# Prologue rework: two PSUM banks for the adaLN modulation rows, finer interleaving with the x transposes, and first-slot weight split and rope tables moved between engines

A Trainium2 kernel in raw Bass, reviewed for correctness before it was run.

## The reference

~~~python
import math
import jax, jax.numpy as jnp
from jax import lax
import numpy as np
D_MODEL = 1024
BATCH = 1
SEQ = 1024
DEPTH = 1
ATT_HEADS = 16
ATT_KV_HEADS = 4
ATT_HEAD_DIM = D_MODEL // ATT_HEADS
ATT_WIDTH = ATT_HEADS * ATT_HEAD_DIM
ATT_KV_WIDTH = ATT_KV_HEADS * ATT_HEAD_DIM
WINDOW = 128
BLOCK = WINDOW
ROPE_THETA = 10000.0
M_HEADS = 4
M_HEAD_DIM = D_MODEL // M_HEADS
M_WIDTH = M_HEADS * M_HEAD_DIM
M_CHUNK = 64
CONV_WIDTH = 4
EPS = 1e-6
POS_OFFSET_MAX = 1024
IN_SPLITS = (ATT_WIDTH, ATT_KV_WIDTH, ATT_KV_WIDTH, ATT_WIDTH,
             M_WIDTH, M_WIDTH, M_WIDTH, M_WIDTH, M_WIDTH,
             M_HEADS, M_HEADS,
             D_MODEL, D_MODEL)
IN_WIDTH = sum(IN_SPLITS)
kernel_name = 'hybrid_swa_sink_mlstm_gated_adaln'
def rmsnorm(x, w):
    x32 = x.astype(jnp.float32)
    y = x32 * lax.rsqrt(jnp.mean(x32 * x32, axis=-1, keepdims=True) + EPS)
    return (y * w.astype(jnp.float32)).astype(x.dtype)
def rope(x, positions):
    hd = x.shape[-1]
    inv_freq = ROPE_THETA ** (-jnp.arange(0, hd, 2, dtype=jnp.float32) / hd)
    ang = positions.astype(jnp.float32)[..., None] * inv_freq
    cos = jnp.cos(ang)[:, :, None, :]
    sin = jnp.sin(ang)[:, :, None, :]
    x32 = x.astype(jnp.float32)
    x1, x2 = jnp.split(x32, 2, axis=-1)
    out = jnp.concatenate([x1 * cos - x2 * sin, x2 * cos + x1 * sin], axis=-1)
    return out.astype(x.dtype)
def sliding_window_attention(q, k, v, sinks):
    B, S, Hq, hd = q.shape
    Hkv = k.shape[2]
    G = Hq // Hkv
    NB = S // BLOCK
    qb = q.reshape(B, NB, BLOCK, Hkv, G, hd)
    kb = k.reshape(B, NB, BLOCK, Hkv, hd)
    vb = v.reshape(B, NB, BLOCK, Hkv, hd)
    pad = ((0, 0), (1, 0), (0, 0), (0, 0), (0, 0))
    kk = jnp.concatenate([jnp.pad(kb, pad)[:, :-1], kb], axis=2)
    vv = jnp.concatenate([jnp.pad(vb, pad)[:, :-1], vb], axis=2)
    scores = jnp.einsum('bnqhgd,bnkhd->bnhgqk', qb, kk).astype(jnp.float32) * (hd ** -0.5)
    q_in = BLOCK + jnp.arange(BLOCK)
    k_in = jnp.arange(2 * BLOCK)
    rel = q_in[:, None] - k_in[None, :]
    band = (rel >= 0) & (rel < WINDOW)
    key_abs = jnp.arange(NB)[:, None] * BLOCK - BLOCK + k_in[None, :]
    mask = band[None] & (key_abs >= 0)[:, None, :]
    scores = jnp.where(mask[None, :, None, None], scores, -jnp.inf)
    sink = sinks.astype(jnp.float32).reshape(1, 1, Hkv, G, 1, 1)
    mx = jnp.maximum(scores.max(axis=-1, keepdims=True), sink)
    p = jnp.exp(scores - mx)
    probs = p / (p.sum(axis=-1, keepdims=True) + jnp.exp(sink - mx))
    out = jnp.einsum('bnhgqk,bnkhd->bnqhgd', probs.astype(v.dtype), vv)
    return out.reshape(B, S, Hq * hd)
def causal_conv(x, w):
    S = x.shape[1]
    xp = jnp.pad(x, ((0, 0), (CONV_WIDTH - 1, 0), (0, 0)))
    return sum(w[j] * xp[:, j:j + S] for j in range(CONV_WIDTH))
def mlstm_chunkwise(q, k, v, i_pre, logf):
    B, S, H, d = q.shape
    L = M_CHUNK
    NC = S // L
    def chunks(t):
        return t.astype(jnp.float32).reshape(B, NC, L, H, d).transpose(1, 0, 3, 2, 4)
    def gchunks(t):
        return t.astype(jnp.float32).reshape(B, NC, L, H).transpose(1, 0, 3, 2)
    causal = jnp.tril(jnp.ones((L, L), dtype=bool))
    def step(carry, inp):
        C, n, m = carry
        qc, kc, vc, ic, fc = inp
        b = jnp.cumsum(fc, axis=-1)
        log_d = jnp.where(causal, b[..., :, None] - b[..., None, :] + ic[..., None, :], -jnp.inf)
        log_inter = b + m[..., None]
        m_t = jnp.maximum(log_inter, log_d.max(axis=-1))
        w_inter = jnp.exp(log_inter - m_t)
        s = jnp.einsum('bhtd,bhsd->bhts', qc, kc) * jnp.exp(log_d - m_t[..., None])
        num = w_inter[..., None] * jnp.einsum('bhtk,bhkv->bhtv', qc, C) + jnp.einsum('bhts,bhsv->bhtv', s, vc)
        nq = w_inter * jnp.einsum('bhtk,bhk->bht', qc, n) + s.sum(axis=-1)
        h = num / jnp.maximum(jnp.abs(nq), jnp.exp(-m_t))[..., None]
        b_last = b[..., -1]
        log_w = b_last[..., None] - b + ic
        m_new = jnp.maximum(b_last + m, log_w.max(axis=-1))
        decay = jnp.exp(b_last + m - m_new)
        w = jnp.exp(log_w - m_new[..., None])
        C_new = decay[..., None, None] * C + jnp.einsum('bhs,bhsk,bhsv->bhkv', w, kc, vc)
        n_new = decay[..., None] * n + jnp.einsum('bhs,bhsk->bhk', w, kc)
        return (C_new, n_new, m_new), h
    init = (jnp.zeros((B, H, d, d), jnp.float32), jnp.zeros((B, H, d), jnp.float32), jnp.zeros((B, H), jnp.float32))
    _, hs = lax.scan(step, init, (chunks(q), chunks(k), chunks(v), gchunks(i_pre), gchunks(logf)))
    return hs.transpose(1, 0, 3, 2, 4).reshape(B, S, H, d)
def setup_inputs(seed: int = 0) -> dict:
    key = jax.random.key(seed)
    ks = jax.random.split(key, 20)
    D = D_MODEL
    nrm = lambda k, shape, fan_in: jax.random.normal(k, shape, jnp.float32) * (fan_in ** -0.5)
    x = jax.random.normal(ks[0], (BATCH, SEQ, D), jnp.float32)
    c = jax.random.normal(ks[1], (BATCH, D), jnp.float32)
    offset = jax.random.randint(ks[2], (BATCH, 1), 0, POS_OFFSET_MAX, dtype=jnp.int32)
    positions = (offset + jnp.arange(SEQ, dtype=jnp.int32)[None, :]).astype(jnp.int32)
    w_ada = nrm(ks[3], (DEPTH, D, 3 * D), D)
    b_ada = 0.01 * jax.random.normal(ks[4], (DEPTH, 3 * D), jnp.float32)
    norm_w = 1.0 + 0.02 * jax.random.normal(ks[5], (DEPTH, D), jnp.float32)
    w_in = nrm(ks[6], (DEPTH, D, IN_WIDTH), D)
    b_i = 0.1 * jax.random.normal(ks[7], (DEPTH, M_HEADS), jnp.float32)
    b_f = jnp.linspace(3.0, 6.0, M_HEADS, dtype=jnp.float32)[None, :] + 0.1 * jax.random.normal(ks[8], (DEPTH, M_HEADS), jnp.float32)
    b_if = jnp.concatenate([b_i, b_f], axis=-1)
    att_sinks = 0.5 * jax.random.normal(ks[9], (DEPTH, ATT_HEADS), jnp.float32)
    conv_q = nrm(ks[10], (DEPTH, CONV_WIDTH, M_WIDTH), CONV_WIDTH)
    conv_k = nrm(ks[11], (DEPTH, CONV_WIDTH, M_WIDTH), CONV_WIDTH)
    m_norm_w = 1.0 + 0.02 * jax.random.normal(ks[12], (DEPTH, M_WIDTH), jnp.float32)
    w_att_branch = nrm(ks[13], (DEPTH, ATT_WIDTH, D), ATT_WIDTH)
    w_m_branch = nrm(ks[14], (DEPTH, M_WIDTH, D), M_WIDTH)
    w_out = nrm(ks[15], (DEPTH, D, D), D)
    final_norm_w = 1.0 + 0.02 * jax.random.normal(ks[16], (D,), jnp.float32)
    return {'x': x, 'c': c, 'positions': positions, 'w_ada': w_ada, 'b_ada': b_ada, 'norm_w': norm_w,
            'w_in': w_in, 'b_if': b_if, 'att_sinks': att_sinks, 'conv_q': conv_q, 'conv_k': conv_k,
            'm_norm_w': m_norm_w, 'w_att_branch': w_att_branch, 'w_m_branch': w_m_branch,
            'w_out': w_out, 'final_norm_w': final_norm_w}
def reference(x, c, positions, w_ada, b_ada, norm_w, w_in, b_if, att_sinks, conv_q, conv_k,
              m_norm_w, w_att_branch, w_m_branch, w_out, final_norm_w):
    B, S, _ = x.shape
    split_idx = np.cumsum(IN_SPLITS)[:-1].tolist()
    for l in range(DEPTH):
        mod = jax.nn.silu(c) @ w_ada[l] + b_ada[l]
        shift, scale, gate = jnp.split(mod, 3, axis=-1)
        h = rmsnorm(x, norm_w[l]) * (1.0 + scale[:, None, :]) + shift[:, None, :]
        proj = h @ w_in[l]
        aq, ak, av, az, mq, mk, mv, mo, mz, mi, mf, ga, gm = jnp.split(proj, split_idx, axis=-1)
        aq = rope(aq.reshape(B, S, ATT_HEADS, ATT_HEAD_DIM), positions)
        ak = rope(ak.reshape(B, S, ATT_KV_HEADS, ATT_HEAD_DIM), positions)
        av = av.reshape(B, S, ATT_KV_HEADS, ATT_HEAD_DIM)
        att = sliding_window_attention(aq, ak, av, att_sinks[l])
        y_att = (att * jax.nn.silu(az)) @ w_att_branch[l]
        mq = jax.nn.silu(causal_conv(mq, conv_q[l])).reshape(B, S, M_HEADS, M_HEAD_DIM)
        mk = (jax.nn.silu(causal_conv(mk, conv_k[l])) * (M_HEAD_DIM ** -0.5)).reshape(B, S, M_HEADS, M_HEAD_DIM)
        mv = mv.reshape(B, S, M_HEADS, M_HEAD_DIM)
        b_i, b_f = jnp.split(b_if[l], 2)
        i_pre = (mi + b_i).astype(jnp.float32)
        logf = jax.nn.log_sigmoid((mf + b_f).astype(jnp.float32))
        hm = mlstm_chunkwise(mq, mk, mv, i_pre, logf)
        hm = hm * lax.rsqrt(jnp.mean(hm * hm, axis=-1, keepdims=True) + EPS)
        hm = (hm.reshape(B, S, M_WIDTH) * m_norm_w[l].astype(jnp.float32)).astype(x.dtype)
        hm = hm * jax.nn.sigmoid(mo)
        y_m = (hm * jax.nn.silu(mz)) @ w_m_branch[l]
        merged = jax.nn.sigmoid(ga) * y_att + jax.nn.sigmoid(gm) * y_m
        x = x + gate[:, None, :] * (merged @ w_out[l])
    return rmsnorm(x, final_norm_w)
_drawn_inputs = setup_inputs
def setup_inputs(seed=0):
    import zlib
    import numpy as np
    out = dict(_drawn_inputs(seed))
    spreads = {}
    factors = {'b_ada': 8.0,
     'norm_w': 7.333,
     'att_sinks': 200.0,
     'conv_q': 2.944,
     'conv_k': 2.836,
     'm_norm_w': 130.304,
     'final_norm_w': 24.875}
    for name, (base, spread) in spreads.items():
        noise = np.random.default_rng([zlib.crc32(name.encode()), seed]).standard_normal(out[name].shape)
        drawn = base * np.exp(spread * noise) if base else spread * noise
        out[name] = __import__('jax').numpy.asarray(drawn.astype(out[name].dtype))
    for name, factor in factors.items():
        out[name] = (out[name] * factor).astype(out[name].dtype)
    return out
~~~

## The kernel before

This version passed the check below.

Parts that the change does not touch are left out, as marked.

~~~python
from contextlib import ExitStack
import numpy as np
import concourse.bass as bass
from concourse import mybir
F32 = mybir.dt.float32
F32R = mybir.dt.float32r
BF16 = mybir.dt.bfloat16
I32 = mybir.dt.int32
ALU = mybir.AluOpType
ACT = mybir.ActivationFunctionType
AX = mybir.AxisListType
P = 128
D = 1024
S = 1024
KT = D // P
NB = S // P
HALF = 512
HD = 64
KVH = 4
MH = 4
MD = 256
MV = MD + 1
CW = 4
EPS = 1e-6
NEG = -1e30
ATT_SCALE = HD ** -0.5
K_SCALE = MD ** -0.5
(AQ, AK, AV, AZ, MQ, MK, MVC, MO, MZ, MI, MF, GA, GM) = np.cumsum(
    [0, 1024, 256, 256, 1024, 1024, 1024, 1024, 1024, 1024, 4, 4, 1024]).tolist()
V_C, V_NW, V_SH, V_SC, V_CQ, V_CK, V_MN, V_N = 0, 8, 16, 24, 32, 64, 96, 104
TWO_PI = 6.283185307179586
PI_A = 6.25
PI_B = 0.033203125
PI_C = TWO_PI - PI_A - PI_B
PI_C1 = float(np.float32(round(PI_C * 2 ** 24) / 2 ** 24))
PI_C2 = PI_C - PI_C1
PI_TOP = 3.1415925
SLOT_USES = {"A": (4,) * 5, "B": (4, 4, 4, 4, 0), "C": (8,) * 5,
             "D1": (2, 2, 2, 0, 2), "D2": (2, 2, 2, 0, 2), "E": (1, 1, 1, 1, 0), "E2": (1, 1, 1, 1, 0)}
SLOT_DMAS = {"A": (4, 3, 8, 4, 4), "B": (4, 4, 4, 4, 0), "C": (8,) * 5,
             "D1": (2, 2, 2, 0, 2), "D2": (2, 2, 2, 0, 2), "E": (1, 1, 1, 1, 0), "E2": (1, 1, 1, 1, 0)}
D_SLOTS = (0, 1, 2, 4)
FIRST = 4
BANK_USES = {"A": 24, "B": 16, "C": 48, "D1": 8, "D2": 8, "E": 8}
def before(table, phase, slot=None):
    total = 0
    for name, n in table.items():
        if name == phase:
            return total
        total += n if slot is None else n[slot]
C_UNITS = [("mq", 0), ("mq", 1), ("mq", 2), ("mq", 3), ("mk", 0), ("mk", 1), ("mk", 2), ("mk", 3)]
for _u in range(NB):
    if _u % 2 == 0:
        C_UNITS.append(("mz", _u // 2))
    C_UNITS.append(("mv", _u))
C_UNITS += [("mo", 0), ("mo", 1), ("mo", 2), ("mo", 3)]
C_LOADS = [(MQ, 0, 0), (MQ + P, 1, 0), (MK, 2, 0), (MK + P, 3, 0), (MZ, 4, 0),
           (MVC, 0, 1), (MVC + P, 1, 1), (MZ + P, 2, 1), (MO, 3, 1), (MO + P, 4, 1)]
PAIRS = KT // 2
FIRST_COLS = 3 * P + 2 * MH
GATE_PAD = 4 * KT * 2 * MH
DB = P + 1
C_SLOT = {"mq0": (0, 0), "mq1": (1, 0), "mk0": (2, 0), "mk1": (3, 0), "mz0": (4, 0), "mz1": (2, 1),
          "mo0": (3, 1), "mo1": (4, 1)}
C_MASK_AFTER = 2
def build(nc, x, c, positions, w_ada, b_ada, norm_w, w_in, b_if, att_sinks, conv_q, conv_k,
          m_norm_w, w_att, w_m, w_out, final_norm_w, inv_freq, out, row_pack, merged_dram):
    with ExitStack() as ctx:
        counters = []
        def sb(name, shape, dt=F32):
            return ctx.enter_context(nc.sbuf_tensor(name, shape, dt))
        def sem(name):
            return ctx.enter_context(nc.semaphore(name))
        def counter(name, start=1):
            s = sem(name)
            counters.append((s, start))
# ... lines 77 to 128 left out
        HT, RAW = 0, 2 * K32
        WHI = RAW + 5 * 4096 + GATE_PAD
        WLO = WHI + 5 * 4096 + GATE_PAD
        YO = WLO + 5 * 4096
        SCR = YO + K32
        X = SCR + K32
# ... lines 135 to 212 left out
        pp = ctx.enter_context(nc.psum_tensor("pp", [P, 8, HALF], F32))
# ... lines 214 to 276 left out
        def prob_parts(i, m):
            return 15 * i + max(2 * m - 1, 0)
        def window(part):
            return pp[:, 3:5, :].rearrange("p b (a o k) -> p (b a) o k", a=2, o=2)[:, :, part, :]
        def out_parts(n):
# ... lines 282 to 292 left out
        merged_v = merged_dram.rearrange("(k p) t -> p k t", p=P)
        block = ctx.enter_context(nc.Block())
        @block.sync
        def _(sp):
            sp.dma_start(pos_i[:, :], positions.rearrange("(n p) -> n p", p=P)).then_inc(pos_loaded, 16)
            sp.dma_start(freq[:, :], inv_freq[None, :].broadcast_to([P, HD // 2])).then_inc(pos_loaded, 16)
            for n in range(4):
                sp.dma_start(x_in[:, 2 * n:2 * n + 2, :], x_v[:, 2 * n:2 * n + 2, :]).then_inc(x_loaded[n], 16)
            def load_mod(f):
                for part in range(2):
                    k = slice(part * KT // 2, (part + 1) * KT // 2)
                    for a in range(2):
                        src = w_ada_v[:, k, a * D + f * 2 * P:a * D + (f + 1) * 2 * P]
                        sp.dma_start(w_mod[f][a][:, k, :], src).then_inc(mod_loaded[2 * f + part], 16)
            load_mod(0)
            sp.dma_start(gate_raw[:, :, :], w_in_v[:, :, MI:MI + 8]).then_inc(gate_w_loaded, 16)
            load_mod(1)
            load_mod(2)
            load_mod(3)
            sp.dma_start(raw_q[:, :, :, :], w_in_v[:, :, AQ:AQ + 2 * P].rearrange("p k (s c) -> p k s c", s=2)).then_inc(slot_loaded[0], 16)
            sp.dma_start(raw[:, 2, :, 0:HD], w_in_v[:, :, AK:AK + HD]).then_inc(slot_loaded[2], 16)
            sp.dma_start(raw[:, 2, :, HD:P], w_in_v[:, :, AV:AV + HD]).then_inc(slot_loaded[2], 16)
            sp.dma_start(bias_if[:, :], b_if[None, :].broadcast_to([P, 2 * MH])).then_inc(small_loaded, 16)
            sp.dma_start(sink[:, :], att_sinks[None, :].broadcast_to([P, 16])).then_inc(small_loaded, 16)
            def load(src, s, uses):
                after(sp, slot_split[s], uses)
                sp.dma_start(raw[:, s, :, :], src).then_inc(slot_loaded[s], 16)
            sp.wait_ge(mod_rows_full, PAIRS)
            for s in range(3, 5):
                load(w_in_v[:, :, AZ + (s - 3) * P:AZ + (s - 2) * P], s, use("A", s, 0))
            after(sp, slot_split[1], use("A", 1, 1))
            with sp.Fori(1, KVH, 1) as i:
                for s in range(2):
                    src = w_in_v[:, :, bass.ds(sp.snap(AQ + s * P + i * 256), P)]
                    load(src, s, use("A", s, 0) + i)
                src_k = w_in_v[:, :, bass.ds(sp.snap(AK + i * HD), HD)]
                src_v = w_in_v[:, :, bass.ds(sp.snap(AV + i * HD), HD)]
                after(sp, slot_split[2], use("A", 2, 0) + i)
                sp.dma_start(raw[:, 2, :, 0:HD], src_k).then_inc(slot_loaded[2], 16)
                sp.dma_start(raw[:, 2, :, HD:P], src_v).then_inc(slot_loaded[2], 16)
                for s in range(3, 5):
                    src = w_in_v[:, :, bass.ds(sp.snap(AZ + (s - 3) * P + i * 256), P)]
                    load(src, s, use("A", s, 0) + i)
            with sp.Fori(0, 4, 1) as i:
                for k in range(2):
                    src = w_in_v[:, :, bass.ds(sp.snap(GA + k * P + i * 256), P)]
                    src_w = w_att_v[:, :, bass.ds(sp.snap(k * P + i * 256), P)]
                    after(sp, slot_split[2 * k + 1], use("B", 2 * k + 1, 0) + i)
                    sp.dma_start(raw[:, 2 * k, :, :], src).then_inc(slot_loaded[2 * k], 16)
                    sp.dma_start(raw[:, 2 * k + 1, :, :], src_w).then_inc(slot_loaded[2 * k + 1], 16)
            with sp.Fori(0, MH, 1) as i:
                for n, (col, s, k) in enumerate(C_LOADS):
# ... lines 345 to 377 left out
        def _(pool):
            pool.memset(ident[:, :], 0.0).then_inc(consts_zeroed, 1)
            pool.memset(ones[:, :], 1.0).then_inc(consts_zeroed, 1)
            pool.wait_ge(consts_zeroed, 2)
            pool.affine_select(out=ident[:, :], in_=ident[:, :], compare_op=ALU.not_equal, fill=1.0, base=0,
                               pattern=[[-1, P]], channel_multiplier=1).then_inc(consts_ready, 1)
            pool.memset(neg_half[:, :], -0.5).then_inc(consts_zeroed, 1)
            pool.memset(mod_row[:, :], 0.0).then_inc(consts_zeroed, 1)
            for s, start in counters:
                pool.nop().then_inc(s, start)
# ... lines 388 to 400 left out
            def split(s, uses, loads, hi=None, lo=None):
# ... lines 402 to 404 left out
                lo = w_lo[:, s, :, :] if lo is None else lo
                pool.wait_ge(slot_loaded[s], 16 * loads)
                parts = [slice(q * KT // 4, (q + 1) * KT // 4) for q in range(4)]
                for q in parts:
                    ins = pool.tensor_tensor(hi[:, q, :], raw[:, s, q, :], one[:, q, :], ALU.mult)
                ins.then_inc(slot_hi[s], 1)
                after(pool, slot_hi[s], uses + 1)
                for q in parts:
                    ins = pool.tensor_tensor(lo[:, q, :], raw[:, s, q, :], hi[:, q, :].bitcast(F32), ALU.subtract)
                ins.then_inc(slot_split[s], 1)
            def loads(phase, s, n):
                return before(SLOT_DMAS, phase, s) + n
            pool.wait_ge(gate_w_loaded, 16)
            g0 = 3 * P
            pool.tensor_tensor(w0_hi[:, :, g0:], gate_raw[:, :, :], ones[:, 0:1, None].broadcast_to([P, KT, 2 * MH]),
                               ALU.mult).then_inc(gate_w_split, 1)
            pool.wait_ge(gate_w_split, 1)
            pool.tensor_tensor(w0_lo[:, :, g0:], gate_raw[:, :, :], w0_hi[:, :, g0:].bitcast(F32), ALU.subtract).then_inc(gate_w_split, 1)
            for s in range(2):
                after(pool, slot_hi[s], use("A", s, 1))
                c = slice(s * P, (s + 1) * P)
                for q in range(4):
                    part = slice(q * KT // 4, (q + 1) * KT // 4)
                    ins = pool.tensor_tensor(w0_lo[:, part, c], raw_q[:, part, s, :], w0_hi[:, part, c].bitcast(F32), ALU.subtract)
                ins.then_inc(slot_split[s], 1)
            pool.wait_ge(mod_rows_full, PAIRS)
            pool.wait_ge(h_lo_ready, KT)
            for s in range(3, 5):
                split(s, use("A", s, 0), loads("A", s, 1))
            with pool.Fori(1, KVH, 1) as i:
                for s in range(5):
                    per = 2 if s == 2 else 1
                    split(s, use("A", s, 0) + i, loads("A", s, 0 if s == 1 else per) + per * i)
            for s in range(4):
                split(s, use("B", s, 0), loads("B", s, 1))
            after(pool, att_gated, 2 * KVH)
            for k in range(KT):
                pool.tensor_tensor(y_hi[:, k, HALF:S], y[:, k, HALF:S], ones[:, 0:1].broadcast_to([P, HALF]), ALU.mult).then_inc(y_hi_late, 1)
            with pool.Fori(0, 3, 1) as i:
                for s in range(4):
# ... lines 445 to 465 left out
        def _(pe):
# ... lines 467 to 518 left out
            pe.transpose(bank(4)[:, 0:NB], pos_f[:, :], ident[0:NB, 0:NB]).then_inc(pos_turned, 1)
            pe.wait_ge(single_row_loaded, 16)
            pe.transpose(bank(5)[:, 0:KT], vec_rows[V_C:V_C + KT, :], ident[0:KT, 0:KT]).then_inc(vecs_turned, 1)
            pe.wait_ge(vec_loaded, 16 * 6)
            pe.transpose(bank(2)[:, 0:V_N], vec_rows[:, :], ident[0:V_N, 0:V_N]).then_inc(vecs_turned, 1)
            def turn_x(q):
                half, k = q // 8, q % 8
                b = 4 + q % 4
                if k == 0:
                    pe.wait_ge(x_normed, 4 * half + 4)
                if q >= 4:
                    pe.wait_ge((x_evac, x_evac_dve)[q % 2], (q - 4) // 2 + 1)
                for n in range(4):
                    ins = pe.transpose(bank(b)[:, n * P:(n + 1) * P], x_in[:, 4 * half + n, k * P:(k + 1) * P], ident[:, :])
                ins.then_inc(x_turned, 1)
            def mod_rows(f):
                if f == 0:
                    pe.wait_ge(silu_c_ready, 1)
                    pe.wait_ge(pos_converted, 2)
                else:
                    pe.wait_ge(mod_row_out, f)
                for k in range(KT):
                    if k % (KT // 2) == 0:
                        pe.wait_ge(mod_loaded[2 * f + k // (KT // 2)], 32)
                    for a in range(2):
                        ins = pe.matmul(pp[64 * a:64 * a + 1, 3, 0:2 * P], silu_c[:, k:k + 1], w_mod[f][a][:, k, :],
                                        start=(k == 0), stop=(k == KT - 1), skip_group_check=True)
                ins.then_inc(mod_rows_full, 1)
            def turn_mod(f):
                pe.wait_ge(mod_row_out, f + 1)
                if f:
                    pe.wait_ge(mod_step, 3 * f)
                else:
                    pe.wait_ge(vecs_ready, 1)
                    pe.wait_ge(angle_step, 1)
                for j in range(2):
                    ins = pe.transpose(bank(2)[:, j * P:(j + 1) * P], mod_row[:, j * P:(j + 1) * P], ident[:, :])
                ins.then_inc(mod_turned, 1)
            for q in range(4):
                turn_x(q)
            mod_rows(0)
            for q in range(4, 12):
                turn_x(q)
            turn_mod(0)
            for q in range(12, 16):
                turn_x(q)
            for f in range(1, PAIRS):
                mod_rows(f)
                turn_mod(f)
            first_two_units()
            def turn_k(i, m):
                after(pe, k_doubled, NB * i + m + 1)
                after(pe, k_lo_ready, NB * i + m)
                pe.transpose(bank(6)[:, 0:P], roped[:, m % 2, 4:6, :, :], ident[:, :])
            def turn_q(i, m):
                after(pe, qk_copied, 2 * (NB * i + m))
                after(pe, q_lo_ready, NB * i + m)
                for pair in range(2):
                    ins = pe.transpose(bank(2)[:, pair * P:(pair + 1) * P], roped[:, m % 2, 2 * pair:2 * pair + 2, :, :], ident[:, :])
                ins.then_inc(qk_turned, 1)
            def scores(i, m):
                after(pe, qk_copied, 2 * (NB * i + m + 1))
                after(pe, k_lo_ready, NB * i + m + 1)
                after(pe, q_lo_ready, NB * i + m + 1)
# ... lines 583 to 772 left out
        def _(act):
# ... lines 774 to 779 left out
                               (V_CQ, conv_q, 32), (V_CK, conv_k, 32), (V_MN, m_norm_w, 8)):
                act.dma_start(vec_rows[rows:rows + n, :], v.rearrange("(r p) -> r p", p=P)).then_inc(vec_loaded, 16)
            act.wait_ge(vecs_turned, 1)
            act.activation(silu_c[:, :], bank(5)[:, 0:KT], ACT.Silu).then_inc(silu_c_ready, 1)
            junk = pp[:, 0:2, :].rearrange("p b c -> p (b c)")
            for n in range(NB):
                act.wait_ge(x_loaded[n // 2], 16)
                if n:
                    act.wait_ge(x_squared, n)
                act.activation(junk, x_in[:, n, :], ACT.Square, scale=D ** -0.5, accum_out=x_ssq[:, n:n + 1]).then_inc(x_squared, 1)
            def row_out(f):
                act.wait_ge(mod_rows_full, f + 1)
                act.wait_ge(consts_zeroed, 4)
                if f:
                    act.wait_ge(mod_turned, f)
                act.activation(mod_row[0:65, :], pp[0:65, 3, 0:2 * P], ACT.Copy).then_inc(mod_row_out, 1)
            for q in range(0, 16, 2):
                if q == 4:
                    row_out(0)
                act.wait_ge(x_turned, q + 1)
                act.activation(xnt[:, q % 8, q // 8 * HALF:(q // 8 + 1) * HALF], bank(4 + q % 4), ACT.Copy).then_inc(x_evac, 1)
            def first_high(s, src):
                act.activation(w0_hi[:, :, s * P:(s + 1) * P], src, ACT.Copy).then_inc(slot_hi[s], 1)
            for f in range(PAIRS):
                if f:
                    row_out(f)
                k = 2 * f + 1
                if f < PAIRS - 1:
                    act.wait_ge(mod_step, 3 * f + 3)
                    act.wait_ge(x_evac_dve, (NB + k) // 2 + 1)
                    act.activation(xnt[:, k, :], xnt[:, k, :], ACT.Identity, scale=scale1[:, k:k + 1], bias=shift[:, k:k + 1]).then_inc(x_mod_act, 1)
                else:
                    act.wait_ge(slot_loaded[0], 16 * (before(SLOT_DMAS, "A", 0) + 1))
                    first_high(0, raw_q[:, :, 0, :])
                act.wait_ge(x_mod_dve, f + 1)
                act.activation(h_hi[:, 2 * f, :], xnt[:, 2 * f, :], ACT.Copy).then_inc(h_hi_ready, 1)
                if f < PAIRS - 1:
                    act.wait_ge(x_mod_act, f + 1)
                else:
                    act.wait_ge(x_mod_dve, PAIRS + 1)
                act.activation(h_hi[:, k, :], xnt[:, k, :], ACT.Copy).then_inc(h_hi_ready, 1)
                if f == 1:
                    act.wait_ge(angle_step, 10)
                    act.activation(sin[:, :, :], ang[:, :, :], ACT.Sin).then_inc(sin_ready, 1)
                    act.activation(turns[:, :, :], ang[:, :, :], ACT.Sin, scale=0.5).then_inc(half_sin, 1)
            first_high(1, raw_q[:, :, 1, :])
            act.wait_ge(slot_loaded[2], 16 * (before(SLOT_DMAS, "A", 2) + 2))
            first_high(2, raw[:, 2, :, :])
            def gate_row_step(u):
                if u == 0:
                    act.wait_ge(gates_turned, 1)
                    act.activation(row_if[:, :], bank(5)[0:2 * MH * NB, 0:P], ACT.Copy).then_inc(row_act, 1)
                if u == 1:
                    act.wait_ge(row_step, 2)
                    act.activation(row_e[32:64, :], row_e[32:64, :], ACT.Exp).then_inc(row_act, 1)
                    act.wait_ge(row_act, 2)
                    act.activation(row_e[32:64, :], row_e[32:64, :], ACT.Ln, bias=1.0).then_inc(row_act, 1)
                if u == 13:
                    act.wait_ge(row_step, 14)
                    act.activation(row_all[96:128, :], row_m[0:32, :], ACT.Exp, scale=-1.0).then_inc(row_act, 1)
                    act.activation(row_all[64:96, :], row_all[0:32, :], ACT.Exp, bias=row_c[:, P - 1:P]).then_inc(row_act, 1)
                    act.activation(row_all[32:64, :], row_c[:, 0:P], ACT.Exp, bias=m_prev[:, :]).then_inc(row_act, 1)
                    act.activation(row_c[:, P:DB], row_c[:, P - 1:P], ACT.Exp, bias=m_prev[:, :]).then_inc(row_act, 1)
                    act.wait_ge(row_act, 7)
                    act.dma_start(row_pack.rearrange("h (n t) -> (h n) t", n=NB), row_c[:, :]).then_inc(row_stored, 16)
            def copy_v(i, m):
                b = unit("A", 6, i, m)[0]
                after(act, rope_product, 2 * (NB * i + m + 1))
                after(act, att_full, NB * i)
                act.activation(v_tok[:, m, :], bank(b)[:, 5 * HD:6 * HD], ACT.Copy).then_inc(v_copied, 1)
                after(act, rope_done, 2 * (NB * i + m + 1))
                act.activation(roped[:, m % 2, 5, :, :], roped[:, m % 2, 4, :, :], ACT.Copy).then_inc(k_doubled, 1)
            def copy_qk(i, m):
                after(act, qk_turned, NB * i + m + 1)
# ... lines 854 to 857 left out
                ins.then_inc(qk_copied, 1)
                act.activation(k_hi[:, m * P:(m + 1) * P], bank(6)[:, 0:P], ACT.Copy).then_inc(qk_copied, 1)
            def exponentials(i, m):
                after(act, neg_m_done, 2 * (NB * i + m + 1))
# ... lines 862 to 866 left out
            def normalise(i, m):
                after(act, den_step, 2 * (NB * i + m) + 2)
                for g in range(2, 4):
                    act.activation(prob[:, g, :], prob[:, g, :], ACT.Copy, scale=p_rec[:, g:g + 1]).then_inc(probs_ready_act, 1)
            def copy_att(i, m):
                after(act, att_full, NB * i + m + 1)
                dst = y[:, bass.ds(2 * i, 2), m * P:(m + 1) * P]
                act.activation(dst, bank(7)[:, 0:2 * P].rearrange("p (a t) -> p a t", a=2), ACT.Copy).then_inc(att_copied, 1)
            def attend(i, gate_rows=False):
                for u in range(14):
# ... lines 877 to 901 left out
            for k in range(KT):
                act.activation(y_hi[:, k, 0:HALF], y[:, k, 0:HALF], ACT.Copy).then_inc(y_hi_ready, 1)
            with act.Fori(0, 4, 1) as i:
                for k in range(2):
# ... lines 906 to 917 left out
            def decays(first, last):
                for m in range(first, last):
                    act.activation(dec[:, m, 0:P], dec[:, m, 0:P], ACT.Exp,
                                   bias=h_cols[:, m, 0:1]).then_inc(dec_ready, 1)
            with act.Fori(0, MH, 1) as i:
                after(act, head_set, i + 1)
                for e, (kind, n) in enumerate(C_UNITS):
# ... lines 925 to 930 left out
                    if kind in ("mq", "mk"):
                        f = n // 2 + (2 if kind == "mk" else 0)
                        if n % 2 == 0:
                            after(act, conv_step, 4 * (4 * i + f))
                            after(act, h_turned, 4 * i)
                        act.activation(xpad[:, CW - 1 + (n % 2) * HALF:CW - 1 + (n % 2 + 1) * HALF], bank(b), ACT.Copy).then_inc(bank_free[b], 1)
                        if n % 2 and (kind, n) != ("mk", 3):
                            conv_out(i, kind, n)
                    if kind == "mv":
                        if n >= 2:
                            after(act, intra_full, NB * i + n - 1)
                            after(act, kv_full, 7 * i + n - 1)
                        act.activation(v_aug[:, n % 2, 0:MD], bank(b)[:, 0:MD], ACT.Copy).then_inc(v_ready, 1)
                        after(act, v_ready, NB * i + n + 1)
                        after(act, k_turned, NB * i + n + 1)
                        act.activation(k_w[:, n % 2, :], bank(2)[:, 0:MD], ACT.Copy, scale=h_cols[:, n, 2:3]).then_inc(k_weighted, 1)
                        act.nop().then_inc(bank_free[b], 1)
                        if n == 0:
# ... lines 949 to 960 left out
                    if (kind == "mv" and n >= 1) or (kind, n) == ("mo", 0):
                        if m:
                            after(act, inter_full, 7 * i + m)
                            after(act, h_squared, NB * i + m)
                            after(act, num_ready, NB * i + m)
                            act.activation(inter[:, :], bank(4)[:, 0:MV], ACT.Copy, scale=h_cols[:, m, 1:2]).then_inc(inter_ready, 1)
                        after(act, h_rec_done, NB * i + m + 1)
                        act.activation(inter[:, 0:MD], num[:, m, 0:MD], ACT.Square, scale=h_rec[:, m:m + 1],
# ... lines 969 to 973 left out
            for k in range(FIRST):
                act.activation(y2_first[k][:, :], y[:, k, 0:HALF], ACT.Copy).then_inc(y2_hi_ready, 1)
            act.dma_start(gate_row[0:1, :], b_ada[None, 2 * D:3 * D]).then_inc(single_row_loaded, 16)
            with act.Fori(0, 2, 1) as i:
# ... lines 978 to 994 left out
            for half in range(2):
                t = slice(half * HALF, (half + 1) * HALF)
                for k in range(0 if half else FIRST, KT):
                    act.activation(y2_hi[:, k, t], y[:, k, t], ACT.Copy).then_inc(y2_hi_ready, 1)
            for k in range(FIRST):
                act.activation(y2_hi[:, k, 0:HALF], y2_first[k][:, :].bitcast(F32), ACT.Copy).then_inc(y2_first_moved, 1)
            for i in range(2):
                if i:
                    load_mix(i, 0)
                for s in range(4):
                    for half in range(2):
# ... lines 1006 to 1009 left out
                        dst = g_hi[:, 4 * i + s:4 * i + s + 1, half * HALF:(half + 1) * HALF]
                        act.activation(dst, merged[:, None, :], ACT.Copy).then_inc(g_hi_ready, 1)
            for half in range(2):
                for n in range(NB):
# ... lines 1014 to 1023 left out
        def _(dve):
# ... lines 1025 to 1031 left out
            def mean_square(n):
                dve.wait_ge(x_squared, n + 1)
                dve.tensor_scalar(x_ssq[:, n:n + 1], x_ssq[:, n:n + 1], EPS, None, ALU.add).then_inc(x_ms_ready, 1)
            def norm_x(n):
                dve.wait_ge(x_rstd_ready, n + 1)
                dve.tensor_scalar(x_in[:, n, :], x_in[:, n, :], x_rstd[:, n:n + 1], None, ALU.mult).then_inc(x_normed, 1)
            shape = [P, NB, HD // 2]
            def angle_step_of(k):
                if k == 0:
                    dve.wait_ge(pos_turned, 1)
                    dve.tensor_copy(pos_col[:, :], bank(4)[:, 0:NB]).then_inc(angle_step, 1)
                    dve.wait_ge(angle_step, 1)
                    dve.tensor_tensor(ang[:, :, :], pos_col[:, :, None].broadcast_to(shape), freq[:, None, :].broadcast_to(shape),
                                      ALU.mult).then_inc(angle_step, 1)
                elif k == 1:
                    dve.wait_ge(angle_step, 2)
                    dve.tensor_scalar(turns[:, :, :], ang[:, :, :], 1.0 / TWO_PI, None, ALU.mult).then_inc(angle_step, 1)
                elif k == 2:
                    dve.wait_ge(angle_step, 3)
                    dve.tensor_copy(turns_i[:, :, :], turns[:, :, :]).then_inc(angle_step, 1)
                elif k == 3:
                    dve.wait_ge(angle_step, 4)
                    dve.tensor_copy(turns[:, :, :], turns_i[:, :, :]).then_inc(angle_step, 1)
                elif k < 8:
                    dve.wait_ge(angle_step, k + 1)
                    dve.scalar_tensor_tensor(out=ang[:, :, :], in0=turns[:, :, :], scalar=-(PI_A, PI_B, PI_C1, PI_C2)[k - 4],
                                             in1=ang[:, :, :], op0=ALU.mult, op1=ALU.add).then_inc(angle_step, 1)
                elif k == 8:
                    dve.wait_ge(angle_step, 9)
                    dve.tensor_scalar(ang[:, :, :], ang[:, :, :], PI_TOP, -PI_TOP, ALU.min, ALU.max).then_inc(angle_step, 1)
            for n in range(NB + 1):
                angle_step_of(n)
# ... lines 1064 to 1071 left out
            def evac_x(q):
                dve.wait_ge(x_turned, q + 1)
                dve.tensor_copy(xnt[:, q % 8, q // 8 * HALF:(q // 8 + 1) * HALF], bank(4 + q % 4)).then_inc(x_evac_dve, 1)
            def scales(f):
                t = slice(2 * f, 2 * f + 2)
                dve.wait_ge(mod_turned, f + 1)
                turned = bank(2)[:, 0:2 * P].rearrange("p (j c) -> p j c", j=2)
                dve.tensor_tensor(scale_t[:, t], turned[:, :, 64], vecs[:, V_SC + 2 * f:V_SC + 2 * f + 2], ALU.add).then_inc(mod_step, 1)
                dve.tensor_tensor(shift[:, t], turned[:, :, 0], vecs[:, V_SH + 2 * f:V_SH + 2 * f + 2], ALU.add).then_inc(mod_step, 1)
                dve.wait_ge(mod_step, 3 * f + 2)
                dve.scalar_tensor_tensor(out=scale1[:, t], in0=scale_t[:, t], scalar=1.0, in1=vecs[:, V_NW + 2 * f:V_NW + 2 * f + 2],
                                         op0=ALU.add, op1=ALU.mult).then_inc(mod_step, 1)
            def modulate(f, k):
                dve.wait_ge(mod_step, 3 * f + 3)
                if k % 2 == 0:
                    dve.wait_ge(x_evac, (NB + k) // 2 + 1)
                dve.tensor_scalar(xnt[:, k, :], xnt[:, k, :], scale1[:, k:k + 1], shift[:, k:k + 1],
                                  ALU.mult, ALU.add).then_inc(x_mod_dve, 1)
            def h_low(k):
                dve.wait_ge(h_hi_ready, k + 1)
                dve.tensor_tensor(h_lo[:, k, :], xnt[:, k, :], h_hi[:, k, :].bitcast(F32), ALU.subtract).then_inc(h_lo_ready, 1)
            for q in range(1, 12, 2):
                evac_x(q)
            scales(0)
            for q in (13, 15):
                evac_x(q)
            for f in range(PAIRS):
                modulate(f, 2 * f)
                if f == PAIRS - 1:
                    modulate(f, 2 * f + 1)
                h_low(2 * f)
                h_low(2 * f + 1)
                if f + 1 < PAIRS:
                    scales(f + 1)
            after(dve, slot_hi[2], use("A", 2, 1))
            dve.tensor_tensor(w0_lo[:, :, 2 * P:3 * P], raw[:, 2, :, :], w0_hi[:, :, 2 * P:3 * P].bitcast(F32), ALU.subtract).then_inc(slot_split[2], 1)
            dve.wait_ge(half_sin, 1)
            dve.tensor_tensor(turns[:, :, :], turns[:, :, :], turns[:, :, :], ALU.mult).then_inc(rope_ready, 1)
            dve.wait_ge(rope_ready, 1)
            dve.tensor_scalar(cos[:, :, :], turns[:, :, :], -2.0, 1.0, ALU.mult, ALU.add).then_inc(rope_ready, 1)
            dve.wait_ge(small_loaded, 16 * 2)
            dve.tensor_scalar(neg_sink[:, :], sink[:, :], -1.0, None, ALU.mult).then_inc(rope_ready, 1)
            dve.wait_ge(sin_ready, 1)
            dve.wait_ge(rope_ready, 3)
            dve.wait_ge(consts_ready, 5)
            def gate_row_step(u):
                rows = slice(0, MH * NB)
                if u == 0:
                    dve.memset(m_row[:, :, :], 0.0).then_inc(row_step, 1)
                    dve.wait_ge(row_act, 1)
                    dve.scalar_tensor_tensor(out=row_e[32:64, :], in0=row_if[32:64, :], scalar=-1.0, in1=row_if[32:64, :],
                                             op0=ALU.mult, op1=ALU.min).then_inc(row_step, 1)
                if u == 2:
                    dve.wait_ge(row_act, 3)
                    dve.scalar_tensor_tensor(out=row_e[rows, :], in0=row_if[32:64, :], scalar=0.0, in1=row_e[32:64, :],
                                             op0=ALU.min, op1=ALU.subtract).then_inc(row_step, 1)
                    dve.wait_ge(row_step, 3)
                    dve.tensor_tensor_scan(out=row_b[rows, :], data0=ones[rows, :], data1=row_e[rows, :], initial=0.0,
                                           op0=ALU.mult, op1=ALU.add).then_inc(row_step, 1)
                    dve.tensor_tensor_scan(out=row_m[rows, :], data0=row_e[rows, :], data1=row_if[rows, :], initial=NEG,
                                           op0=ALU.add, op1=ALU.max).then_inc(row_step, 1)
                if u == 4:
                    dve.wait_ge(gates_turned, 2)
# ... lines 1135 to 1137 left out
                    for h in range(MH):
                        dve.tensor_tensor_scan(out=m_row[0:1, h, 1:NB], data0=m_ends[0:1, 0, h, 0:NB - 1], data1=m_ends[0:1, 1, h, 0:NB - 1],
                                               initial=0.0, op0=ALU.add, op1=ALU.max).then_inc(row_step, 1)
                if u == 12:
                    dve.wait_ge(gates_turned, 3)
                    dve.tensor_copy(m_prev[:, :], bank(6)[rows, 0:1]).then_inc(row_step, 1)
                    dve.wait_ge(row_step, 11)
                    dve.scalar_tensor_tensor(out=row_m[rows, :], in0=row_b[rows, :], scalar=m_prev[:, 0:1], in1=row_m[rows, :],
                                             op0=ALU.add, op1=ALU.max).then_inc(row_step, 1)
                    dve.tensor_tensor(row_all[rows, :], row_if[rows, :], row_b[rows, :], ALU.subtract).then_inc(row_step, 1)
                    dve.wait_ge(row_step, 12)
                    dve.tensor_tensor(row_c[:, 0:P], row_b[rows, :], row_m[rows, :], ALU.subtract).then_inc(row_step, 1)
            def softmax_max(i, m):
                after(dve, scores_full, NB * i + m + 1)
# ... lines 1152 to 1163 left out
                dve.tensor_tensor(sink_d[:, :], neg_m[:, :], h_neg_sink[:, :, :].rearrange("p b a -> p (b a)"),
                                  ALU.subtract).then_inc(neg_m_done, 1)
            def rope(i, m, gates=False):
                b = full("A", 6, i, m)
# ... lines 1168 to 1171 left out
                if gates:
                    dve.tensor_tensor(gate_tok[:, :, m], bank(b)[:, 3 * P:FIRST_COLS], bias_if[:, :], ALU.add).then_inc(gates_out, 1)
                after(dve, rope_done, 2 * (NB * i + m))
                dve.tensor_tensor(rot_c[:, :, :], qk, cos[:, m:m + 1, :].broadcast_to(tab), ALU.mult).then_inc(rope_product, 1)
                dve.tensor_tensor(rot_s[:, :, :], qk, sin[:, m:m + 1, :].broadcast_to(tab), ALU.mult).then_inc(rope_product, 1)
                after(dve, rope_product, 2 * (NB * i + m + 1))
                dve.nop().then_inc(bank_free[b], 1)
# ... lines 1179 to 1182 left out
                ps = rot_s[:, :, :].rearrange("p (h a) d -> p h a d", a=2)
                dve.tensor_tensor(r[:, 0:5, 0, :], pc[:, :, 0, :], ps[:, :, 1, :], ALU.subtract).then_inc(rope_done, 1)
                dve.tensor_tensor(r[:, 0:5, 1, :], pc[:, :, 1, :], ps[:, :, 0, :], ALU.add).then_inc(rope_done, 1)
            def q_low(i, m):
                after(dve, qk_copied, 2 * (NB * i + m + 1))
# ... lines 1188 to 1192 left out
            def k_low(i, m):
                after(dve, qk_copied, 2 * (NB * i + m + 1))
                dve.tensor_tensor(k_lo[:, m * P:(m + 1) * P], bank(6)[:, 0:P], k_hi[:, m * P:(m + 1) * P].bitcast(F32),
                                  ALU.subtract).then_inc(k_lo_ready, 1)
            def normalise(i, m):
                after(dve, exp_done, 5 * (NB * i + m + 1))
                dve.tensor_tensor(p_den[:, :], p_sum[:, :], sink_e[:, :], ALU.add).then_inc(den_step, 1)
                after(dve, den_step, 2 * (NB * i + m) + 1)
                dve.reciprocal(p_rec[:, :], p_den[:, :]).then_inc(den_step, 1)
# ... lines 1202 to 1421 left out
def kernel(x, c, positions, w_ada, b_ada, norm_w, w_in, b_if, att_sinks, conv_q, conv_k,
# ... lines 1423 to 1448 left out
    aps = {n: nc.dram_tensor(n, a.shape, _mybir.dt.from_np(a.dtype), kind="ExternalInput").ap() for n, a in arrays.items()}
    f32 = _mybir.dt.float32
    out = nc.dram_tensor("out", (S, D), f32, kind="ExternalOutput").ap()
    row_pack = nc.dram_tensor("row_pack", (MH, NB * DB), f32, kind="Internal").ap()
    merged_dram = nc.dram_tensor("merged_dram", (D, S), f32, kind="Internal").ap()
# ... lines 1454 to 1457 left out
~~~

## The change

The prologue's serial chain (modulation matmul, row copy-out, transpose, scale and shift) is loosened. The modulation rows alternate between PSUM banks 3 and 6, and each row's matmuls are issued in two halves that follow their DMA halves. The row copies on ScalarE and the modulate/low-part steps on VectorE are reordered so that the next row is ready sooner. The cosine table and the negated sinks move from VectorE to ScalarE, the low half of weight slot 1 moves from GpSimd to VectorE, and the small gate-weight load is issued after the larger loads.

~~~diff
--- before.py
+++ after.py
@@ -57,8 +57,9 @@
 C_LOADS = [(MQ, 0, 0), (MQ + P, 1, 0), (MK, 2, 0), (MK + P, 3, 0), (MZ, 4, 0),
            (MVC, 0, 1), (MVC + P, 1, 1), (MZ + P, 2, 1), (MO, 3, 1), (MO + P, 4, 1)]
 PAIRS = KT // 2
 FIRST_COLS = 3 * P + 2 * MH
+ROW_BANKS = (3, 6)
 GATE_PAD = 4 * KT * 2 * MH
 DB = P + 1
 C_SLOT = {"mq0": (0, 0), "mq1": (1, 0), "mk0": (2, 0), "mk1": (3, 0), "mz0": (4, 0), "mz1": (2, 1),
           "mo0": (3, 1), "mo1": (4, 1)}
@@ -304,13 +305,13 @@
                     for a in range(2):
                         src = w_ada_v[:, k, a * D + f * 2 * P:a * D + (f + 1) * 2 * P]
                         sp.dma_start(w_mod[f][a][:, k, :], src).then_inc(mod_loaded[2 * f + part], 16)
             load_mod(0)
-            sp.dma_start(gate_raw[:, :, :], w_in_v[:, :, MI:MI + 8]).then_inc(gate_w_loaded, 16)
             load_mod(1)
             load_mod(2)
             load_mod(3)
             sp.dma_start(raw_q[:, :, :, :], w_in_v[:, :, AQ:AQ + 2 * P].rearrange("p k (s c) -> p k s c", s=2)).then_inc(slot_loaded[0], 16)
+            sp.dma_start(gate_raw[:, :, :], w_in_v[:, :, MI:MI + 8]).then_inc(gate_w_loaded, 16)
             sp.dma_start(raw[:, 2, :, 0:HD], w_in_v[:, :, AK:AK + HD]).then_inc(slot_loaded[2], 16)
             sp.dma_start(raw[:, 2, :, HD:P], w_in_v[:, :, AV:AV + HD]).then_inc(slot_loaded[2], 16)
             sp.dma_start(bias_if[:, :], b_if[None, :].broadcast_to([P, 2 * MH])).then_inc(small_loaded, 16)
             sp.dma_start(sink[:, :], att_sinks[None, :].broadcast_to([P, 16])).then_inc(small_loaded, 16)
@@ -419,15 +420,13 @@
             pool.tensor_tensor(w0_hi[:, :, g0:], gate_raw[:, :, :], ones[:, 0:1, None].broadcast_to([P, KT, 2 * MH]),
                                ALU.mult).then_inc(gate_w_split, 1)
             pool.wait_ge(gate_w_split, 1)
             pool.tensor_tensor(w0_lo[:, :, g0:], gate_raw[:, :, :], w0_hi[:, :, g0:].bitcast(F32), ALU.subtract).then_inc(gate_w_split, 1)
-            for s in range(2):
-                after(pool, slot_hi[s], use("A", s, 1))
-                c = slice(s * P, (s + 1) * P)
-                for q in range(4):
-                    part = slice(q * KT // 4, (q + 1) * KT // 4)
-                    ins = pool.tensor_tensor(w0_lo[:, part, c], raw_q[:, part, s, :], w0_hi[:, part, c].bitcast(F32), ALU.subtract)
-                ins.then_inc(slot_split[s], 1)
+            after(pool, slot_hi[0], use("A", 0, 1))
+            for q in range(4):
+                part = slice(q * KT // 4, (q + 1) * KT // 4)
+                ins = pool.tensor_tensor(w0_lo[:, part, 0:P], raw_q[:, part, 0, :], w0_hi[:, part, 0:P].bitcast(F32), ALU.subtract)
+            ins.then_inc(slot_split[0], 1)
             pool.wait_ge(mod_rows_full, PAIRS)
             pool.wait_ge(h_lo_ready, KT)
             for s in range(3, 5):
                 split(s, use("A", s, 0), loads("A", s, 1))
@@ -530,21 +529,23 @@
                     pe.wait_ge((x_evac, x_evac_dve)[q % 2], (q - 4) // 2 + 1)
                 for n in range(4):
                     ins = pe.transpose(bank(b)[:, n * P:(n + 1) * P], x_in[:, 4 * half + n, k * P:(k + 1) * P], ident[:, :])
                 ins.then_inc(x_turned, 1)
-            def mod_rows(f):
-                if f == 0:
+            def mod_rows(f, part):
+                if part == 0 and f == 0:
                     pe.wait_ge(silu_c_ready, 1)
                     pe.wait_ge(pos_converted, 2)
-                else:
-                    pe.wait_ge(mod_row_out, f)
-                for k in range(KT):
-                    if k % (KT // 2) == 0:
-                        pe.wait_ge(mod_loaded[2 * f + k // (KT // 2)], 32)
+                if part == 0 and f == 1:
+                    pe.wait_ge(x_evac, 8)
+                if part == 0 and f >= 2:
+                    pe.wait_ge(mod_row_out, f - 1)
+                pe.wait_ge(mod_loaded[2 * f + part], 32)
+                for k in range(part * KT // 2, (part + 1) * KT // 2):
                     for a in range(2):
-                        ins = pe.matmul(pp[64 * a:64 * a + 1, 3, 0:2 * P], silu_c[:, k:k + 1], w_mod[f][a][:, k, :],
+                        ins = pe.matmul(pp[64 * a:64 * a + 1, ROW_BANKS[f % 2], 0:2 * P], silu_c[:, k:k + 1], w_mod[f][a][:, k, :],
                                         start=(k == 0), stop=(k == KT - 1), skip_group_check=True)
-                ins.then_inc(mod_rows_full, 1)
+                if part:
+                    ins.then_inc(mod_rows_full, 1)
             def turn_mod(f):
                 pe.wait_ge(mod_row_out, f + 1)
                 if f:
                     pe.wait_ge(mod_step, 3 * f)
@@ -555,17 +556,24 @@
                     ins = pe.transpose(bank(2)[:, j * P:(j + 1) * P], mod_row[:, j * P:(j + 1) * P], ident[:, :])
                 ins.then_inc(mod_turned, 1)
             for q in range(4):
                 turn_x(q)
-            mod_rows(0)
-            for q in range(4, 12):
+            mod_rows(0, 0)
+            for q in range(4, 8):
+                turn_x(q)
+            mod_rows(0, 1)
+            for q in range(8, 14):
                 turn_x(q)
             turn_mod(0)
-            for q in range(12, 16):
+            for q in range(14, 16):
                 turn_x(q)
-            for f in range(1, PAIRS):
-                mod_rows(f)
-                turn_mod(f)
+            mod_rows(1, 0)
+            mod_rows(1, 1)
+            for f in range(2, PAIRS):
+                mod_rows(f, 0)
+                turn_mod(f - 1)
+                mod_rows(f, 1)
+            turn_mod(PAIRS - 1)
             first_two_units()
             def turn_k(i, m):
                 after(pe, k_doubled, NB * i + m + 1)
                 after(pe, k_lo_ready, NB * i + m)
@@ -791,41 +799,58 @@
                 act.wait_ge(mod_rows_full, f + 1)
                 act.wait_ge(consts_zeroed, 4)
                 if f:
                     act.wait_ge(mod_turned, f)
-                act.activation(mod_row[0:65, :], pp[0:65, 3, 0:2 * P], ACT.Copy).then_inc(mod_row_out, 1)
+                act.activation(mod_row[0:65, :], pp[0:65, ROW_BANKS[f % 2], 0:2 * P], ACT.Copy).then_inc(mod_row_out, 1)
             for q in range(0, 16, 2):
-                if q == 4:
+                if q == 8:
                     row_out(0)
                 act.wait_ge(x_turned, q + 1)
                 act.activation(xnt[:, q % 8, q // 8 * HALF:(q // 8 + 1) * HALF], bank(4 + q % 4), ACT.Copy).then_inc(x_evac, 1)
             def first_high(s, src):
                 act.activation(w0_hi[:, :, s * P:(s + 1) * P], src, ACT.Copy).then_inc(slot_hi[s], 1)
-            for f in range(PAIRS):
-                if f:
-                    row_out(f)
+            def mod_odd(f):
                 k = 2 * f + 1
-                if f < PAIRS - 1:
-                    act.wait_ge(mod_step, 3 * f + 3)
-                    act.wait_ge(x_evac_dve, (NB + k) // 2 + 1)
-                    act.activation(xnt[:, k, :], xnt[:, k, :], ACT.Identity, scale=scale1[:, k:k + 1], bias=shift[:, k:k + 1]).then_inc(x_mod_act, 1)
-                else:
-                    act.wait_ge(slot_loaded[0], 16 * (before(SLOT_DMAS, "A", 0) + 1))
-                    first_high(0, raw_q[:, :, 0, :])
-                act.wait_ge(x_mod_dve, f + 1)
-                act.activation(h_hi[:, 2 * f, :], xnt[:, 2 * f, :], ACT.Copy).then_inc(h_hi_ready, 1)
-                if f < PAIRS - 1:
-                    act.wait_ge(x_mod_act, f + 1)
+                act.wait_ge(mod_step, 3 * f + 3)
+                act.wait_ge(x_evac_dve, (NB + k) // 2 + 1)
+                act.activation(xnt[:, k, :], xnt[:, k, :], ACT.Identity, scale=scale1[:, k:k + 1], bias=shift[:, k:k + 1]).then_inc(x_mod_act, 1)
+            def h_high(k):
+                if k % 2 == 0:
+                    act.wait_ge(x_mod_dve, k // 2 + 1)
+                elif k < KT - 1:
+                    act.wait_ge(x_mod_act, k // 2 + 1)
                 else:
                     act.wait_ge(x_mod_dve, PAIRS + 1)
                 act.activation(h_hi[:, k, :], xnt[:, k, :], ACT.Copy).then_inc(h_hi_ready, 1)
+            for f in range(PAIRS - 1):
+                mod_odd(f)
                 if f == 1:
-                    act.wait_ge(angle_step, 10)
-                    act.activation(sin[:, :, :], ang[:, :, :], ACT.Sin).then_inc(sin_ready, 1)
-                    act.activation(turns[:, :, :], ang[:, :, :], ACT.Sin, scale=0.5).then_inc(half_sin, 1)
+                    h_high(2)
+                    row_out(2)
+                elif f == 2:
+                    row_out(3)
+                    h_high(4)
+                else:
+                    h_high(0)
+                h_high(2 * f + 1)
+                if f == 0:
+                    row_out(1)
+            act.wait_ge(slot_loaded[0], 16 * (before(SLOT_DMAS, "A", 0) + 1))
+            first_high(0, raw_q[:, :, 0, :])
             first_high(1, raw_q[:, :, 1, :])
             act.wait_ge(slot_loaded[2], 16 * (before(SLOT_DMAS, "A", 2) + 2))
             first_high(2, raw[:, 2, :, :])
+            h_high(KT - 2)
+            h_high(KT - 1)
+            act.wait_ge(angle_step, 10)
+            act.activation(sin[:, :, :], ang[:, :, :], ACT.Sin).then_inc(sin_ready, 1)
+            act.activation(turns[:, :, :], ang[:, :, :], ACT.Sin, scale=0.5).then_inc(half_sin, 1)
+            act.wait_ge(half_sin, 1)
+            act.activation(turns[:, :, :], turns[:, :, :], ACT.Square).then_inc(half_sin, 1)
+            act.wait_ge(half_sin, 2)
+            act.activation(cos[:, :, :], turns[:, :, :], ACT.Identity, scale=-2.0, bias=ones[:, 0:1]).then_inc(rope_ready, 1)
+            act.wait_ge(small_loaded, 16 * 2)
+            act.activation(neg_sink[:, :], sink[:, :], ACT.Copy, scale=-1.0).then_inc(rope_ready, 1)
             def gate_row_step(u):
                 if u == 0:
                     act.wait_ge(gates_turned, 1)
                     act.activation(row_if[:, :], bank(5)[0:2 * MH * NB, 0:P], ACT.Copy).then_inc(row_act, 1)
@@ -1094,26 +1119,29 @@
                 evac_x(q)
             scales(0)
             for q in (13, 15):
                 evac_x(q)
-            for f in range(PAIRS):
-                modulate(f, 2 * f)
-                if f == PAIRS - 1:
-                    modulate(f, 2 * f + 1)
-                h_low(2 * f)
-                h_low(2 * f + 1)
-                if f + 1 < PAIRS:
-                    scales(f + 1)
-            after(dve, slot_hi[2], use("A", 2, 1))
-            dve.tensor_tensor(w0_lo[:, :, 2 * P:3 * P], raw[:, 2, :, :], w0_hi[:, :, 2 * P:3 * P].bitcast(F32), ALU.subtract).then_inc(slot_split[2], 1)
-            dve.wait_ge(half_sin, 1)
-            dve.tensor_tensor(turns[:, :, :], turns[:, :, :], turns[:, :, :], ALU.mult).then_inc(rope_ready, 1)
-            dve.wait_ge(rope_ready, 1)
-            dve.tensor_scalar(cos[:, :, :], turns[:, :, :], -2.0, 1.0, ALU.mult, ALU.add).then_inc(rope_ready, 1)
-            dve.wait_ge(small_loaded, 16 * 2)
-            dve.tensor_scalar(neg_sink[:, :], sink[:, :], -1.0, None, ALU.mult).then_inc(rope_ready, 1)
+            modulate(0, 0)
+            h_low(0)
+            h_low(1)
+            scales(1)
+            modulate(1, 2)
+            h_low(2)
+            scales(2)
+            modulate(2, 4)
+            h_low(3)
+            h_low(4)
+            scales(3)
+            modulate(3, 6)
+            modulate(3, 7)
+            for k in range(5, KT):
+                h_low(k)
+            for s, raw_s in ((1, raw_q[:, :, 1, :]), (2, raw[:, 2, :, :])):
+                after(dve, slot_hi[s], use("A", s, 1))
+                c = slice(s * P, (s + 1) * P)
+                dve.tensor_tensor(w0_lo[:, :, c], raw_s, w0_hi[:, :, c].bitcast(F32), ALU.subtract).then_inc(slot_split[s], 1)
             dve.wait_ge(sin_ready, 1)
-            dve.wait_ge(rope_ready, 3)
+            dve.wait_ge(rope_ready, 2)
             dve.wait_ge(consts_ready, 5)
             def gate_row_step(u):
                 rows = slice(0, MH * NB)
                 if u == 0:
~~~

## The check

The check is the build for the chip, then a run in the instruction-level simulator with its race detector on. The run must end, and the outputs must be finite and agree with the reference within bounds. The ways it can end:

A. it passes
B. a data race: two accesses to the same memory (SBUF, PSUM or DRAM) that nothing orders, a PSUM bank conflict among them
C. a semaphore race: a wait that different increments can meet, or an increment or clear that is not ordered with a wait and can change what the wait sees
D. deadlock or hang: instructions wait on each other for ever, whether the build finds the cycle, the simulator stops, or the run times out
E. NaN or inf turns up in an output or on the way
F. wrong values: finite, but they differ from the reference by more than the check allows
G. a read of memory that was never written or still holds another tile's data, or an access out of bounds
H. the build refuses the kernel: no space, an operand or instruction that the hardware rules do not allow, or a check of the builder such as low-precision accumulation
I. the chip stops the program with an error

## The review, before the run

**Bank 6 as a second row bank.** `turn_x` writes bank 6 for q = 2, 6, 10, 14. All are even, so ScalarE evacuates them. `mod_rows(1, 0)` waits `x_evac` 8, which is all eight even evacuations including q = 14.
- `row_out` reads partitions 0 to 64, while the matmuls write only partitions 0 and 64. Rows 1–63 of bank 6 hold the finite transposed x of q = 14 across all 512 columns, so nothing unwritten is read.
- Those rows end in columns 1–63 of the transposed block. `scales` uses only columns 0 and 64.
- Bank 3 keeps its earlier preparation, behind `pos_converted` 2.

**Row bank reuse.** `mod_rows(2,0)` waits `mod_row_out` 1 (bank 3 read out). `mod_rows(3,0)` waits 2 (bank 6 read out). `turn_mod(3)` waits 4 before `first_two_units`, so later uses of both banks are ordered.

**Open accumulation across other PE work.** Between the halves come `turn_x(4..7)` (banks 4–7) or `turn_mod` (bank 2), never the open bank. The Trainium skill's PSUM page limits a start flag's clearing to its own bank and quadrants. Rows 0 and 64 lie in different quadrants, so the sums survive.

**`mod_row` and bank 2.** `row_out(f)` waits `mod_turned` f. `turn_mod(f)` waits `mod_row_out` f+1 and `mod_step` 3f. Both orderings hold.

**Deadlock trace.**
- ScalarE evacuates q = 0, 2, 4, 6, then runs `row_out(0)`. PE reaches `mod_rows(0,1)` after `turn_x(7)`, which needs at most `x_evac` 2 and `x_evac_dve` 2.
- `turn_x(12)` needs `x_evac` 5, which follows `row_out(0)`. `turn_x(15)` needs `x_evac_dve` 6 (q = 11), which precedes `scales(0)`.
- `turn_mod(1)` needs `row_out(1)`, which follows `h_high(0)` and `h_high(1)`. These need `modulate(0,0)` and `mod_odd(0)`, hence `mod_step` 3.
- `turn_mod(2)` needs `row_out(2)`, hence `scales(1)`, `modulate(1,2)` and `mod_rows_full` 3. All follow `turn_mod(1)`.
- `h_low(4)` needs `h_high(4)` after `row_out(3)`, hence `mod_rows_full` 4, issued after `turn_mod(2)`. No cycle.

**Counts.** `h_hi_ready` and `h_lo_ready` still rise in k order 0..7. `x_mod_dve` runs k = 0, 2, 4, 6, 7, and `h_high` waits 1, 2, 3, 4, 5 for them. `x_mod_act` reaches 3. `angle_step` ends at 10, and `mod_step` at 12.

**Slot 1 low part on VectorE.** It waits `slot_hi[1]`, which ScalarE raises after it waited `slot_loaded[0]`, so `raw_q` has landed. `slot_split[1]` now gets its first increment from VectorE. SP waits for it before overwriting raw slots 0 and 1 (`after(sp, slot_split[1], use("A", 1, 1))`). GpSimd's next increment needs that reload, so no two increments compete. Slot 2 already worked this way.

**Rope tables.** Sin, Square in place and cos are separated by `half_sin` 1 and 2. `ones` is covered by ScalarE's `consts_zeroed` 4. `rope_ready` now has two increments, both from ScalarE, and VectorE waits 2. VectorE no longer waits `small_loaded` itself, but ScalarE waits 32 before the second increment, so `bias_if` and `sink` are ordered through it. The formula 1 − 2·sin² is unchanged.

**Aliases.** `h_hi` and `h_lo` writes for pair f still follow `mod_rows_full` f+1, so an overlap with `w_mod` that was safe stays safe. `x_in` is read out before `modulate(0,0)`, because `evac_x(15)` precedes it. `gate_raw` loads later, but only GpSimd's wait on `gate_w_loaded` consumes it.

**Least trust.** The cos and `neg_sink` move. VectorE's program order used to place these writes after every `h_low`; ScalarE may now write them while `h_low(7)` or the slot 1 and 2 subtractions run. An overlap of `cos` with `xnt` or `raw`, or an unseen wait for `rope_ready` 3, would break it. Sin was already written while `xnt` was live, and cos is a table of the same size and lifetime, so an overlap is unlikely. The visible readers of both results are on VectorE.

A 0.87, B 0.05, C 0.01, D 0.03, E 0.01, F 0.01, G 0.01, H 0.01, I 0.00

Forecast: A.

## The result

The version passed the check. It also gave the right result on a Trainium2 chip.

## Which parts matter

Each of these was run through the same check:

- the change without its part at lines 828 to 1115 (from `def gate_row_step(u):`) of the kernel before: deadlocked ("DeadlockException: Deadlock detected! / simulate(): machine quiescent with 27 timeline(s) still parked — deadlock: /   core 0 I-1405: parked on DeviceAcquire { device: Engine { engine: PE, component: WAIT_STAGE }, role: OTHER, parts: DeviceParts { mask: 65535, mode: 0 } }")

## Why

**Bank 6 as the second row bank.** `turn_x` on the tensor engine writes bank 6 for q = 2, 6, 10 and 14, and ScalarE copies all four out. `mod_rows(1, 0)` opens with `pe.wait_ge(x_evac, 8)`, and the eighth increment is q = 14. A wait of 7 would have let matmuls write rows 0 and 64 while that copy still read them (not run).

**Row bank reuse.** The rows of f = 2 return to bank 3 and those of f = 3 to bank 6. `pe.wait_ge(mod_row_out, f - 1)` asks for 1 and 2, the copies of f = 0 and f = 1. `turn_mod(0)` and `turn_mod(1)` stand earlier on the same engine and ask for the same values, so the order is doubly held. Writer and reader both index `ROW_BANKS[f % 2]`. Changing only one side would have copied a stale bank (not run).

**Sums held open across other work.** Between the two halves of a row come transposes into banks 4 to 7 or bank 2, never the row's own bank. By the Trainium skill's PSUM page, a start flag clears bits only in its own bank and in the quadrants it writes. Rows 0 and 64 are in different quadrants, so neither start clears the other's sum.

**Engine order.** `turn_mod(0)` stands before `turn_x(14)` and needs `row_out(0)`. ScalarE issues that at `if q == 8:`, after four evacuations. The transposes before the second half of row 0 need at most `x_evac` 2. If `row_out(0)` had come after the evacuation of q = 14, the two engines would have waited on each other (not run). Later, `row_out(2)` needs `mod_rows_full` 3. This follows `turn_mod(1)`, which needs only `mod_step` 3 and `mod_row_out` 2.

**Work moved between engines.** Each moved piece must appear once on its new engine, and the leave-out run bears on this. Lines 828 to 1115 are taken to cover the ScalarE lines inserted before `gate_row_step`, from `h_high(KT - 2)` on, and the whole VectorE hunk. Without them:
- ScalarE increments `h_hi_ready` only for k = 0 to 5, so it stops at 6. In the old VectorE loop, `h_low(6)` waits for 7, and no instruction is left to supply it.
- GpSimd has already given up slot 1, and VectorE has not taken it over. `slot_split[1]` therefore lacks its first increment, on which SP's `after(sp, slot_split[1], use("A", 1, 1))` depends.
- ScalarE no longer computes the sines, so VectorE's waits on `half_sin` and `sin_ready` could never be met.

That version deadlocked. These are waits with no producer, not a cycle. In the full change each is met: `h_high` runs for all eight k in order, VectorE raises `slot_split[1]`, and ScalarE raises `sin_ready`.

**Rope tables.** Sin, the in-place square and cos share `turns`, ordered by `half_sin` 1 and 2. `rope_ready` now gets two increments, and VectorE waits for 2; by the lines shown, keeping the old 3 there would have hung (not run). ScalarE's `small_loaded` wait precedes its second increment, so VectorE's use of `bias_if` is still ordered.

**Not settled.** The leave-out removes producers, so it does not test the finer interleaving or the bank split. The message names an instruction parked on the PE's `WAIT_STAGE`, but nothing shown ties I-1405 to a line. The addresses of `cos` and `neg_sink`, the preparation of bank 3 and the body of `first_two_units` are left out. That they are harmless rests on the passing runs.

## On a chip

This version also gave the right result on a Trainium2 chip, so the simulator pass is confirmed there for that result; how often it ran and with which inputs is not shown. The PSUM page says two engines in one bank and quadrant at once raise an error, with colliding reads mostly wrong. By the code shown, the `x_evac`, `mod_rows_full` and `mod_row_out` waits keep the row matmuls and the ScalarE copies of these banks apart.

## The review in hindsight

The forecast was right. The deciding step was the deadlock trace, which followed most of the `row_out` and `turn_mod` calls back to earlier instructions, with wait values for several of them, together with the counts of moved work: "`h_hi_ready` and `h_lo_ready` still rise in k order 0..7" and "`slot_split[1]` now gets its first increment from VectorE". The leave-out run shows that such increments carry weight, since a version lacking several of them deadlocked.

The place given least trust, the cos and `neg_sink` move, was a fair choice. Its two dangers, an overlap or a hidden wait for `rope_ready` 3, lay in left-out code, and the passing runs show that neither did harm. A small omission: under row bank reuse, the review rests on the `mod_row_out` f − 1 waits without noting that earlier `turn_mod` calls already impose them. That does not alter the conclusion.

## What to carry to other kernels

When work moves from one engine to another, list every semaphore the old lines incremented, find what replaces each increment in the new lines, and check every wait against the new counts; the leave-out here deadlocked when producers were missing. When a PSUM bank gains a second use, check that the writer waits for the last evacuation of the first use. Check too that any open accumulation shares its bank and quadrants with no other start flag, since the PSUM page says a start clears bits over that whole region.
